# A change to a kernel

A Trainium2 kernel in Tile for eight cores. Each change is traced through the code before it is run; then its result is given, and at the end why.

## The inputs

From the reference program:

~~~python
D_MODEL = 2048
BATCH = 1
SEQ = 256
DEPTH = 1
CHUNK = 64
N_META = 16
ATT_HEADS = 16
ATT_HEAD_DIM = 128
ATT_WIDTH = ATT_HEADS * ATT_HEAD_DIM
CONV_WIDTH = D_MODEL
CONV_GROUPS = 16
CONV_K = 3
Q_BLOCK = 128
EPS = 1e-6
_IN_SIZES = (ATT_WIDTH, ATT_WIDTH, ATT_WIDTH, ATT_HEADS, ATT_WIDTH,
             CONV_WIDTH, CONV_WIDTH, CONV_WIDTH, CONV_WIDTH, D_MODEL, D_MODEL)
N_IN = 4 * ATT_WIDTH + ATT_HEADS + 4 * CONV_WIDTH + 2 * D_MODEL
kernel_name = "fox_shortconv_gated_hybrid_block"
_drawn_inputs = setup_float32
def setup_float32(seed: int = 0) -> dict:
    key = jax.random.key(0)
    ks = jax.random.split(key, 11)
    f32 = jnp.float32
    x = jax.random.normal(ks[0], (BATCH, SEQ, D_MODEL), f32)
    meta_tokens = jax.random.normal(ks[1], (N_META, D_MODEL), f32)
    norm_gain = 1.0 + 0.01 * jax.random.normal(ks[2], (DEPTH, D_MODEL), f32)
    w_in = jax.random.normal(ks[3], (DEPTH, D_MODEL, N_IN), f32) * D_MODEL ** -0.5
    b_f = (jnp.linspace(1.0, 6.0, ATT_HEADS, dtype=f32)[None, :]
           + 0.1 * jax.random.normal(ks[4], (DEPTH, ATT_HEADS), f32))
    conv_w = jax.random.normal(ks[5], (DEPTH, CONV_K, CONV_WIDTH), f32) * CONV_K ** -0.5
    w_att_o = jax.random.normal(ks[6], (DEPTH, ATT_WIDTH, D_MODEL), f32) * ATT_WIDTH ** -0.5
    w_conv_o = jax.random.normal(ks[7], (DEPTH, CONV_WIDTH, D_MODEL), f32) * CONV_WIDTH ** -0.5
    w_out = jax.random.normal(ks[8], (DEPTH, D_MODEL, D_MODEL), f32) * D_MODEL ** -0.5
    final_gain = 1.0 + 0.01 * jax.random.normal(ks[9], (D_MODEL,), f32)
    return {"x": x, "meta_tokens": meta_tokens, "norm_gain": norm_gain, "w_in": w_in,
            "b_f": b_f, "conv_w": conv_w, "w_att_o": w_att_o, "w_conv_o": w_conv_o,
            "w_out": w_out, "final_gain": final_gain}
def setup_float32(seed=0):
    import zlib
    import numpy as np
    out = dict(_drawn_inputs(seed))
    spreads = {}
    factors = {}
    for name, (base, spread) in spreads.items():
        noise = np.random.default_rng([zlib.crc32(name.encode()), seed]).standard_normal(out[name].shape)
        drawn = base * np.exp(spread * noise) if base else spread * noise
        out[name] = __import__('jax').numpy.asarray(drawn.astype(out[name].dtype))
    for name, factor in factors.items():
        out[name] = (out[name] * factor).astype(out[name].dtype)
    return out
def setup_inputs():
    return {k: jnp.asarray(v).astype(jnp.bfloat16) for k, v in setup_float32(0).items()}
~~~

## The kernel

This version passes the check below.

~~~python
import concourse.bass as bass
from concourse import mybir
from concourse.replica_groups import get_cc_xor_peer_info
from concourse.masks import make_causal_mask, make_identity, make_upper_triangular
AF = mybir.ActivationFunctionType
ALU = mybir.AluOpType
BF = mybir.dt.bfloat16
F32 = mybir.dt.float32
AX = mybir.AxisListType
D = 2048
KB = 16
NM = 16
L = 256
T = NM + L
EPS = 1e-6
OFF = dict(q=0, k=2048, v=4096, f=6144, z=6160, u=8208, gb=10256, gc=12304, zc=14352, ma=16400, mc=18448)
def input_shard_spec():
    r8 = ("core_a", "core_b", "hbm")
    return {
        "b_f": (None, r8),
        "conv_w": (None, None, r8),
        "w_att_o": (None, None, r8),
        "w_conv_o": (None, None, r8),
    }
def kernel(tc, ins, outs):
    nc = tc.nc
    out = outs[0]
    with (
        tc.sbuf_pool(name="const", bufs=1) as cp,
        tc.sbuf_pool(name="wts", bufs=1) as wp,
        tc.sbuf_pool(name="act", bufs=1) as ap_,
        tc.sbuf_pool(name="tmp", bufs=2) as tp,
        tc.tile_pool(name="dram", bufs=1, space=bass.MemoryType.DRAM) as dp,
        tc.psum_pool(name="psp", bufs=4) as psp,
        tc.psum_pool(name="psa", bufs=2) as psa,
        tc.psum_pool(name="pst", bufs=2) as pst,
    ):
        with tc.manual_schedule():
            _body(tc, nc, ins, out, cp, wp, ap_, tp, dp, psp, psa, pst)
def _body(tc, nc, ins, out, cp, wp, ap_, tp, dp, psp, psa, pst):
    ALL = [list(range(8))]
    PIECES = [(0, 128), (128, 64), (192, 64)]
    TOK = [(0, NM), (NM, 128), (NM + 128, 128)]
    x = ins["x"]
    xr = ap_.tile([128, 2, D], BF, name="xr")
    mr = ap_.tile([128, 2, 128], BF, name="mr")
    gc_rows = cp.tile([16, 128], BF, name="gc_rows")
    def load_x(eng, c):
        s = bass.ts(c, 512)
        eng.dma_start(out=xr[:, :, s], in_=x[0, :, s].rearrange("(t p) d -> p t d", p=128))
    load_x(nc.sync, 0)
    load_x(nc.sync, 1)
    nc.scalar.dma_start(out=gc_rows[:], in_=ins["norm_gain"][0].rearrange("(a b) -> a b", b=128))
    nc.scalar.preload_act_table_set("natural_log_exp_and_others")
    warm = cp.tile([128, 512], BF, name="warm", tag="sqjB")
    nc.vector.memset(warm[:], 0.0)
    wps = psa.tile([128, 512], F32, name="att")
    for i in range(7):
        nc.tensor.matmul(wps[:], lhsT=warm[:, 0:128], rhs=warm[:], start=True, stop=True)
    ident = cp.tile([128, 128], BF, name="ident")
    make_identity(nc, ident[:])
    for h in range(2):
        nc.gpsimd.dma_start(out=mr[:, h, :], in_=ins["meta_tokens"][:, bass.ts(h, 1024)].rearrange("t (k c) -> k t c", k=8))
    bfb = cp.tile([128, 2], BF, name="bfb")
    fgb = cp.tile([128, 128], BF, name="fgb")
    fgw = cp.tile([128, 256], BF, name="fgw")
    cw_rows = cp.tile([6, 128], BF, name="cw_rows")
    vs = [ap_.tile([128, 256], BF, name=f"v{i}") for i in range(3)]
    nc.gpsimd.memset(vs[0][:], 0.0)
    mm = cp.tile([128, 128], BF, name="mm")
    make_causal_mask(nc, mm[:], mask_val=-1e30)
    tri = cp.tile([128, T], BF, name="tri")
    nc.vector.memset(tri[:, 128:T], 1.0)
    make_upper_triangular(nc, tri[:, 0:128])
    msx = cp.tile([128, 3], F32, name="msx")
    nc.vector.memset(msx[:], 1.0)
    ssx = cp.tile([128, 2], F32, name="ssx")
    mhalf = cp.tile([128, 3], F32, name="mhalf")
    nc.vector.memset(mhalf[:], -0.5)
    epst = cp.tile([128, 1], F32, name="epst")
    nc.vector.memset(epst[:], EPS)
    fl = cp.tile([128, 3, 2], F32, name="fl")
    nc.vector.memset(fl[:], 0.0)
    nlp = cp.tile([128, 3, 128], BF, name="nlp")
    nc.vector.memset(nlp[:], 0.0)
    cb = cp.tile([128, T], BF, name="cb")
    nc.vector.memset(cb[:], 0.0)
    identf = cp.tile([128, 128], F32, name="identf")
    nc.vector.tensor_copy(out=identf[:], in_=ident[:])
    selv = cp.tile([128, 2], F32, name="selv")
    nc.vector.tensor_tensor(out=selv[:], in0=ident[:, 0:2], in1=ident[:, 32:34], op=ALU.add)
    nc.vector.tensor_tensor(out=selv[:], in0=selv[:], in1=ident[:, 64:66], op=ALU.add)
    sel = [cp.tile([128, 128], BF, name=f"sel{h}") for h in range(2)]
    for h in range(2):
        nc.vector.tensor_copy(out=sel[h][:], in_=selv[:, h : h + 1].to_broadcast([128, 128]))
    msel = cp.tile([128, NM], F32, name="msel")
    nc.vector.tensor_reduce(out=msel[:], in_=identf[:].rearrange("p (k t) -> p t k", k=8), op=ALU.add, axis=AX.X)
    onesb = cp.tile([128, 128], BF, name="onesb")
    nc.vector.memset(onesb[:], 1.0)
    pid = nc.sync.partition_id()
    W = {}
    win = ins["w_in"][0].rearrange("(k p) n -> p k n", p=128)
    issued = []
    def wdma(out_, in_):
        d = nc.sync.dma_start(out=out_, in_=in_)
        if len(issued) >= 3:
            tc.add_manual_dep(d.ins, issued[-3].ins.name, mybir.DependencyInfo(mybir.DependencyClass.Sync, mybir.DependencyReason.DATA), reason="weight stream depth")
        issued.append(d)
    def wtile(key, h):
        if key not in W:
            n = 258 if key == "v" else 256
            W[key] = [wp.tile([128, 8, n], BF, name=f"w_{key}{i}") for i in range(2)]
        return W[key][h]
    def load_w(key, h):
        t = wtile(key, h)
        wdma(t[:, :, 0:256], win[:, 8 * h : 8 * h + 8, bass.ds(pid * 256 + OFF[key], 256)])
        if key == "v":
            with nc.allow_non_contiguous_dma(reason="two forget columns"):
                wdma(t[:, :, 256:258], win[:, 8 * h : 8 * h + 8, bass.ds(pid * 2 + OFF["f"], 2)])
    def load_o(key, src):
        v = src[0].rearrange("(k p) n -> p k n", p=128)
        for h in range(2):
            wdma(wtile(key, h)[:], v[:, 8 * h : 8 * h + 8, :])
    for h in range(2):
        for key in ("q", "k"):
            load_w(key, h)
            if h == 0 and key == "q":
                load_x(nc.sync, 2)
                load_x(nc.sync, 3)
    nc.gpsimd.dma_start(out=bfb[:], in_=ins["b_f"][0:1, :].to_broadcast([128, 2]))
    for key in ("u", "v", "gc", "z", "gb", "zc", "ma", "mc"):
        for h in range(2):
            load_w(key, h)
        if key == "v":
            nc.gpsimd.dma_start(out=cw_rows[:], in_=ins["conv_w"][0].rearrange("j (a b) -> (j a) b", b=128))
    for h in range(2):
        wdma(fgw[:, bass.ts(h, 128)], ins["final_gain"][bass.ds(pid * 128 + 1024 * h, 128)].unsqueeze(0).to_broadcast([128, 128]))
        wdma(fgb[64 * h : 64 * h + 64, :], ins["final_gain"][bass.ds(pid * 128 + 1024 * h, 128)].unsqueeze(0).to_broadcast([64, 128]))
    load_o("ao", ins["w_att_o"])
    load_o("co", ins["w_conv_o"])
    vo = ins["w_out"][0].rearrange("(k p) n -> p k n", p=128)
    def load_wo(h, after=None):
        for g in range(2):
            wdma(wtile("wo", h)[:, :, bass.ts(g, 128)], vo[:, 8 * h : 8 * h + 8, bass.ds(pid * 128 + 1024 * g, 128)])
            if after is not None:
                tc.add_manual_dep(issued[-1].ins, after.ins.name, mybir.DependencyInfo(mybir.DependencyClass.Sync, mybir.DependencyReason.DATA), reason="exchange first")
    load_wo(0)
    xres0 = ap_.tile([128, 2, 128], BF, name="xres0")
    xres = ap_.tile([64, 2, 2, 128], BF, name="xres")
    xv = x[0].rearrange("(i t) (h c) -> t i h c", t=64, h=2)
    for g in range(2):
        nc.sync.dma_start(out=xres0[:, g, :], in_=x[0, 0:128, bass.ds(pid * 128 + 1024 * g, 128)])
        nc.sync.dma_start(out=xres[:, :, g, :], in_=xv[:, 2:4, g, bass.ds(pid * 128, 128)])
    def wk(key, kb):
        return W[key][kb // 8][:, kb % 8, :]
    gps = pst.tile([128, 16], BF, name="tr")
    nc.tensor.transpose(gps[:], gc_rows[:], ident[0:16, 0:16])
    gv = cp.tile([128, 16], F32, name="gv")
    nc.vector.tensor_copy(out=gv[:], in_=gps[:])
    hT = ap_.tile([128, KB, T], BF, name="hT")
    def meta_t():
        ps = pst.tile([128, 2, 128], BF, name="tr")
        for h in range(2):
            nc.tensor.transpose(ps[:, h, :], mr[:, h, :], ident[:])
        nc.vector.tensor_tensor(out=hT[:, :, 0:NM], in0=ps[:].rearrange("p h (k t) -> p (h k) t", k=8), in1=gv[:].unsqueeze(2).to_broadcast([128, KB, NM]), op=ALU.mult)
    def x_t(kp):
        pool, nm_ = (pst, "tr") if kp >= 2 else (psp, "proj")
        ps = pool.tile([128, 2, L], BF, name=nm_)
        for e in range(2):
            c = bass.ts(2 * kp + e, 128)
            nc.tensor.transpose(ps[:, e, 0:128], xr[:, 0, c], ident[:])
            nc.tensor.transpose(ps[:, e, 128:L], xr[:, 1, c], ident[:])
        if kp < 4:
            nc.tensor.matmul(wps[:, 0:128], lhsT=warm[:, 0:128], rhs=warm[:, 0:128], start=True, stop=True)
        if kp % 2 == 0:
            nc.vector.tensor_tensor(out=hT[:, 2 * kp : 2 * kp + 2, NM:T], in0=ps[:], in1=gv[:, 2 * kp : 2 * kp + 2].unsqueeze(2).to_broadcast([128, 2, L]), op=ALU.mult)
        else:
            for e in range(2):
                kb = 2 * kp + e
                if kb == 15:
                    nc.vector.tensor_scalar(out=hT[:, kb, NM:T], in0=ps[:, e, :], scalar1=gv[:, kb : kb + 1], scalar2=None, op0=ALU.mult)
                else:
                    nc.scalar.activation(hT[:, kb, NM:T], ps[:, e, :], AF.Copy, scale=gv[:, kb : kb + 1])
    for kp in range(4):
        if kp == 2:
            meta_t()
        x_t(kp)
    def proj(key, j, lo, n):
        ps = psp.tile([128, n], F32, name="proj")
        for kb in range(KB):
            nc.tensor.matmul(ps[:], lhsT=wk(key, kb)[:, bass.ts(j, 128)], rhs=hT[:, kb, lo : lo + n], start=(kb == 0), stop=(kb == KB - 1))
        return ps
    def f32t(n, nm):
        return tp.tile([128, n], F32, name=nm, tag="f32t", bufs=8)
    qk = [("q", 0, NM, L), ("q", 1, NM, L), ("k", 0, 0, T), ("k", 1, 0, T)]
    qkp = [psp.tile([128, n], F32, name="proj") for (_, _, _, n) in qk]
    bps = psa.tile([128, T], F32, name="att")
    def qk_half(h, i):
        (key, j, lo, n), ps = qk[i], qkp[i]
        for kb in range(8 * h, 8 * h + 8):
            nc.tensor.matmul(ps[:], lhsT=wk(key, kb)[:, bass.ts(j, 128)], rhs=hT[:, kb, lo : lo + n], start=(kb == 0), stop=(kb == KB - 1))
    qk_half(0, 0)
    x_t(4)
    x_t(5)
    qk_half(0, 1)
    x_t(6)
    x_t(7)
    junk_t = [cp.tile([128, D], BF, name="sqjA"), cp.tile([128, 256], BF, name="sqjC"), cp.tile([128, D], BF, name="sqjB")]
    ssp = cp.tile([128, 1], F32, name="ssp")
    mrf = mr[:].rearrange("p h c -> p (h c)")
    nc.vector.scalar_tensor_tensor(out=junk_t[1][:], in0=mrf, scalar=1.0, in1=mrf, op0=ALU.mult, op1=ALU.mult, accum_out=ssp[:])
    mps = psa.tile([NM, 1], F32, name="att")
    qk_half(0, 2)
    nc.tensor.matmul(mps[:], lhsT=msel[:], rhs=ssp[:], start=True, stop=True)
    qk_half(0, 3)
    qk_half(1, 0)
    qk_half(1, 1)
    dgh, dgl = {}, {}
    nc.scalar.activation(junk_t[0][:], xr[:, 0, :], AF.Square, accum_out=ssx[:, 0:1])
    nc.vector.scalar_tensor_tensor(out=junk_t[2][:], in0=xr[:, 1, :], scalar=1.0, in1=xr[:, 1, :], op0=ALU.mult, op1=ALU.mult, accum_out=ssx[:, 1:2])
    nc.vector.tensor_scalar(out=msx[0:NM, 0:1], in0=mps[:], scalar1=1.0 / D, scalar2=EPS, op0=ALU.mult, op1=ALU.add)
    nc.vector.tensor_scalar(out=msx[:, 1:3], in0=ssx[:], scalar1=1.0 / D, scalar2=EPS, op0=ALU.mult, op1=ALU.add)
    rsx = cp.tile([128, 3], F32, name="rsx")
    nc.gpsimd.tensor_tensor(out=rsx[:], in0=msx[:], in1=mhalf[:], op=ALU.pow)
    rs = {i: rsx[0 : TOK[i][1], i : i + 1] for i in range(3)}
    for i in (0, 1, 2):
        n = TOK[i][1]
        dgh[i] = cp.tile([n, n], BF, name=f"dgh{i}")
        nc.vector.tensor_scalar(out=dgh[i][:], in0=ident[0:n, 0:n], scalar1=rs[i], scalar2=None, op0=ALU.mult)
    for i in (0, 1, 2):
        n = TOK[i][1]
        dgl[i] = cp.tile([n, n], BF, name=f"dgl{i}")
        nc.vector.scalar_tensor_tensor(out=dgl[i][:], in0=ident[0:n, 0:n], scalar=rs[i], in1=dgh[i][:], op0=ALU.mult, op1=ALU.subtract)
    for b in range(3):
        o_, n_ = TOK[b]
        nc.tensor.matmul(bps[:, o_ : o_ + n_], lhsT=onesb[0:n_, :], rhs=dgh[b][:], start=True, stop=False)
        nc.tensor.matmul(bps[:, o_ : o_ + n_], lhsT=onesb[0:n_, :], rhs=dgl[b][:], start=False, stop=True)
    qk_half(1, 2)
    qk_half(1, 3)
    rsb = cp.tile([128, T], F32, name="rsb")
    nc.vector.tensor_copy(out=rsb[:], in_=bps[:])
    qT = ap_.tile([128, 2, L], BF, name="qT")
    kT = ap_.tile([128, 2, T], BF, name="kT")
    for j in range(2):
        nc.vector.scalar_tensor_tensor(out=qT[:, j, :], in0=qkp[j][:], scalar=128.0 ** -0.5, in1=rsb[:, NM:T], op0=ALU.mult, op1=ALU.mult)
    for j in range(2):
        nc.vector.tensor_tensor(out=kT[:, j, :], in0=qkp[2 + j][:], in1=rsb[:], op=ALU.mult)
    rsb2 = cp.tile([128, T], F32, name="rsb2")
    nc.vector.tensor_tensor(out=rsb2[:], in0=rsb[:], in1=rsb[:], op=ALU.mult)
    t1s = {}
    def conv_u(j):
        pu = proj("u", j, NM - 2, L + 2)
        t1s[j] = f32t(L + 2, "t1")
        nc.vector.tensor_tensor(out=t1s[j][:], in0=pu[:], in1=rsb2[:, NM - 2 : T], op=ALU.mult)
    conv_u(0)
    conv_u(1)
    for i in (0, 1, 2):
        o_, n = TOK[i]
        ps = psp.tile([128, 258], F32, name="proj")
        if i == 0:
            for kk in range(4):
                for g in range(4):
                    kb = 4 * g + kk
                    nc.tensor.matmul(ps[32 * g : 32 * g + NM, :], lhsT=hT[:, kb, 0:NM], rhs=wk("v", kb), start=(kk == 0), stop=(kk == 3))
            src = tp.tile([NM, 258], F32, name="vm", tag="f32t", bufs=8)
            nc.vector.tensor_copy(out=src[:], in_=ps[0:NM, :])
            for g in range(1, 4):
                nxt = tp.tile([NM, 258], F32, name="vm", tag="f32t", bufs=8)
                nc.vector.tensor_tensor(out=nxt[:], in0=ps[32 * g : 32 * g + NM, :], in1=src[:], op=ALU.add)
                src = nxt
        else:
            for kb in range(KB):
                nc.tensor.matmul(ps[:], lhsT=hT[:, kb, o_ : o_ + n], rhs=wk("v", kb), start=(kb == 0), stop=(kb == KB - 1))
            src = ps
        nc.vector.scalar_tensor_tensor(out=fl[0:n, i, :], in0=src[:, 256:258], scalar=rs[i], in1=bfb[0:n, :], op0=ALU.mult, op1=ALU.add)
        nc.scalar.activation(vs[i][0:n, :], src[:, 0:256], AF.Copy, scale=rs[i])
    ab = cp.tile([128, 6], F32, name="ab")
    flf = fl[:].rearrange("p a b -> p (a b)")
    nc.vector.scalar_tensor_tensor(out=ab[:], in0=flf, scalar=-1.0, in1=flf, op0=ALU.mult, op1=ALU.min)
    ex = cp.tile([128, 6], F32, name="ex")
    nc.scalar.activation(ex[:], ab[:], AF.Exp)
    lnv = cp.tile([128, 6], F32, name="lnv")
    nc.scalar.activation(lnv[:], ex[:], AF.Ln, bias=1.0)
    mx = cp.tile([128, 6], F32, name="mx")
    nc.vector.tensor_scalar(out=mx[:], in0=flf, scalar1=-1.0, scalar2=0.0, op0=ALU.mult, op1=ALU.max)
    nl = cp.tile([128, 3, 2], F32, name="nl")
    nc.vector.tensor_tensor(out=nl[:].rearrange("p a b -> p (a b)"), in0=mx[:], in1=lnv[:], op=ALU.add)
    for lo, hi, n in ((0, 1, NM), (1, 3, 128)):
        nc.vector.tensor_copy(out=nlp[0:n, lo:hi, 0:2], in_=nl[0:n, lo:hi, :])
        nc.vector.tensor_tensor(out=nlp[0:n, lo:hi, 32:34], in0=nl[0:n, lo:hi, :], in1=nlp[0:n, lo:hi, 0:2], op=ALU.subtract)
    a_mine = ap_.tile([128, 2, L], BF, name="a_mine")
    c_mine = ap_.tile([128, 2, L], BF, name="c_mine")
    a_all = ap_.tile([128, 8, 2, L], BF, name="a_all", tag="xr")
    c_all = ap_.tile([128, 8, 2, L], BF, name="c_all")
    m_mine = [ap_.tile([128, 2, n], BF, name=f"m_mine{i}") for i, (_, n) in enumerate(PIECES)]
    m_all = [wp.tile([128, 8, 2, n], BF, name=f"m_all{i}", tag=f"w_{('k0', 'k1', 'v0')[i]}") for i, (_, n) in enumerate(PIECES)]
    o_mine = [ap_.tile([128, 258 if i == 0 else 130], BF, name=f"o_mine{i}") for i in range(3)]
    o_all = [ap_.tile([128, 8, 258 if i == 0 else 130], BF, name=f"o_all{i}") for i in range(3)]
    for i in range(3):
        nc.gpsimd.memset(o_all[i][:], 0.0)
    with tc.collective(
        replica_groups=ALL,
        shared_outs=[a_all[:], c_all[:]] + [t[:] for t in m_all] + [t[:] for t in o_all],
        sems=8,
    ) as cc:
        def gather(slot, every, mine, pat):
            inc = cc.remote_dma_broadcast_einops(every, mine, remote_sem=cc.sems[slot], repeat=pat)
            cc.wait_inc(cc.sems[slot], inc, acquire=[every])
        cps = pst.tile([128, 6], BF, name="tr")
        nc.tensor.transpose(cps[:], cw_rows[:], ident[0:6, 0:6])
        cwv = cp.tile([128, 6], F32, name="cwv")
        nc.vector.tensor_copy(out=cwv[:], in_=cps[:])
        acc4 = {}
        cus = {}
        def conv_cu(j, pg):
            cu = f32t(L + 2, "cu")
            nc.vector.tensor_tensor(out=cu[:], in0=pg[:], in1=t1s[j][:], op=ALU.mult)
            cus[j] = cu
        def conv_taps(j):
            cu = cus[j]
            cw = [cwv[:, 2 * i + j : 2 * i + j + 1] for i in range(3)]
            a1 = f32t(L, "a1")
            nc.scalar.activation(a1[:], cu[:, 0:L], AF.Copy, scale=cw[0])
            a2 = f32t(L, "a2")
            nc.vector.scalar_tensor_tensor(out=a2[:], in0=cu[:, 1 : L + 1], scalar=cw[1], in1=a1[:], op0=ALU.mult, op1=ALU.add)
            a3 = f32t(L, "a3")
            nc.vector.scalar_tensor_tensor(out=a3[:], in0=cu[:, 2 : L + 2], scalar=cw[2], in1=a2[:], op0=ALU.mult, op1=ALU.add)
            acc4[j] = f32t(L, "a4")
            nc.gpsimd.tensor_tensor(out=acc4[j][:], in0=a3[:], in1=rsb[:, NM:T], op=ALU.mult)
        bias, sps, pns, sbs, nms, pes, sms = {}, {}, {}, {}, {}, {}, {}
        def att_cum():
            cum = pst.tile([128, T], F32, name="tr")
            for i in range(3):
                o_, n = TOK[i]
                nc.tensor.matmul(cum[:, o_:T], lhsT=nlp[:, i, :], rhs=tri[:, 0 : T - o_], start=(i == 0), stop=(i == 2))
            c0 = tp.tile([2, T], F32, name="c0", tag="f32t", bufs=8)
            nc.vector.tensor_copy(out=c0[:], in_=cum[32:34, :])
            c1 = tp.tile([2, T], F32, name="c1", tag="f32t", bufs=8)
            nc.vector.tensor_tensor(out=c1[:], in0=cum[0:2, :], in1=c0[:], op=ALU.add)
            nc.vector.tensor_copy(out=cb[0:2, :], in_=c1[:])
            c2 = tp.tile([2, T], F32, name="c2", tag="f32t", bufs=8)
            nc.vector.tensor_tensor(out=c2[:], in0=c1[:], in1=cb[0:2, :], op=ALU.subtract)
            nc.vector.tensor_copy(out=cb[32:34, :], in_=c2[:])
            nc.vector.tensor_tensor(out=cb[64:66, :], in0=c2[:], in1=cb[32:34, :], op=ALU.subtract)
        def att_s(h, qt):
            kn = NM + 128 * (qt + 1)
            s = psa.tile([128, T], F32, name="att")
            nc.tensor.matmul(s[:, 0:kn], lhsT=qT[:, h, bass.ts(qt, 128)], rhs=kT[:, h, 0:kn], start=True, stop=False)
            nc.tensor.matmul(s[:, 0:kn], lhsT=sel[h][:], rhs=cb[:, 0:kn], start=False, stop=False)
            nc.tensor.matmul(s[:, kn - 128 : kn], lhsT=ident[:], rhs=mm[:], start=False, stop=True)
            sps[h, qt] = s
        def att_sm1(h, qt):
            kn = NM + 128 * (qt + 1)
            s = sps[h, qt]
            nm = tp.tile([128, 1], F32, name="nm")
            nc.vector.tensor_reduce(out=nm[:], in_=s[:, 0:kn], op=ALU.max, axis=AX.X, negate=True)
            p = tp.tile([128, T], BF, name="p")
            sm = tp.tile([128, 1], F32, name="sm")
            nc.scalar.activation(p[:, 0:kn], s[:, 0:kn], AF.Exp, bias=nm[:], accum_out=sm[:])
            pes[h, qt], sms[h, qt] = p, sm
        def att_sm2(h, qt):
            kn = NM + 128 * (qt + 1)
            ri = tp.tile([128, 1], F32, name="ri")
            nc.vector.reciprocal(out=ri[:], in_=sms[h, qt][:])
            pn = ap_.tile([128, T], BF, name=f"pn{h}{qt}")
            nc.vector.tensor_scalar(out=pn[:, 0:kn], in0=pes[h, qt][:, 0:kn], scalar1=ri[:], scalar2=None, op0=ALU.mult)
            pns[h, qt] = pn
        pTs = {}
        def att_t(h, qt):
            nk = qt + 2
            tps = pst.tile([128, 3, 128], BF, name="tr")
            for i in range(nk):
                o_ = TOK[i][0]
                nc.tensor.transpose(tps[:, i, :], pns[h, qt][:, o_ : o_ + 128], ident[:])
            pT = tp.tile([128, 3, 128], BF, name="pT")
            nc.vector.tensor_copy(out=pT[:, 0:nk, :], in_=tps[:, 0:nk, :])
            pTs[h, qt] = pT
        def att_pv(h, gz):
            ops = psa.tile([128, 256], F32, name="att")
            for qt in range(2):
                for i in range(qt + 2):
                    nc.tensor.matmul(ops[:, bass.ts(qt, 128)], lhsT=vs[i][:, bass.ts(h, 128)], rhs=pTs[h, qt][:, i, :], start=(i == 0), stop=(i == qt + 1))
            nc.vector.tensor_tensor(out=a_mine[:, h, :], in0=ops[:], in1=gz[:], op=ALU.mult)
        def evac_z(ps):
            zs = f32t(L, "zs")
            nc.vector.tensor_tensor(out=zs[:], in0=ps[:], in1=rsb[:, NM:T], op=ALU.mult)
            return zs
        def silu(zs):
            sg = f32t(L, "sg")
            nc.scalar.activation(sg[:], zs[:], AF.Sigmoid)
            gz = f32t(L, "gz")
            nc.vector.tensor_tensor(out=gz[:], in0=zs[:], in1=sg[:], op=ALU.mult)
            return gz
        pg0 = proj("gc", 0, NM - 2, L + 2)
        att_cum()
        conv_cu(0, pg0)
        conv_taps(0)
        pg1 = proj("gc", 1, NM - 2, L + 2)
        conv_cu(1, pg1)
        pz0 = proj("z", 0, NM, L)
        att_s(0, 0)
        att_s(0, 1)
        att_sm1(0, 0)
        att_sm1(0, 1)
        conv_taps(1)
        zs0 = evac_z(pz0)
        att_sm2(0, 0)
        att_sm2(0, 1)
        pz1 = proj("z", 1, NM, L)
        att_s(1, 0)
        att_s(1, 1)
        att_sm1(1, 0)
        att_sm1(1, 1)
        zs1 = evac_z(pz1)
        pb0 = proj("gb", 0, NM, L)
        att_t(0, 0)
        att_t(0, 1)
        att_sm2(1, 0)
        att_sm2(1, 1)
        gz0 = silu(zs0)
        gz1 = silu(zs1)
        pb1 = proj("gb", 1, NM, L)
        att_t(1, 0)
        att_t(1, 1)
        att_pv(0, gz0)
        def conv_out(j, pb):
            o5 = f32t(L, "o5")
            nc.vector.tensor_tensor(out=o5[:], in0=pb[:], in1=acc4[j][:], op=ALU.mult)
            return o5
        o5 = [conv_out(0, pb0), conv_out(1, pb1)]
        cdone = []
        for j in range(2):
            pz = proj("zc", j, NM, L)
            if j == 0:
                att_pv(1, gz1)
                gather(0, a_all[:], a_mine[:], "R p j t -> S p R j t")
            gz = silu(evac_z(pz))
            cdone.append(nc.vector.tensor_tensor(out=c_mine[:, j, :], in0=o5[j][:], in1=gz[:], op=ALU.mult))
        gather(1, c_all[:], c_mine[:], "R p j t -> S p R j t")
        load_wo(1, cdone[1])
        sgm = {}
        sg_all = cp.tile([128, 4, L], F32, name="sg_all", tag="sqjA")
        for key in ("ma", "mc"):
            for j in range(2):
                zs = evac_z(proj(key, j, NM, L))
                sg = sg_all[:, 2 * (key == "mc") + j, :]
                nc.scalar.activation(sg, zs[:], AF.Sigmoid)
                sgm[key, j] = sg
        nc.scalar.preload_act_table_set("sqrt_and_others")
        def branch(key, every, j, o_, n):
            ps = psp.tile([128, n], F32, name="proj")
            for kb in range(KB):
                nc.tensor.matmul(ps[:], lhsT=wk(key, kb)[:, bass.ts(j, 128)], rhs=every[:, kb // 2, kb % 2, o_ : o_ + n], start=(kb == 0), stop=(kb == KB - 1))
            return ps
        def merge(i):
            o_, n = PIECES[i]
            yas = []
            for j in range(2):
                ya = branch("ao", a_all, j, o_, n)
                y1 = tp.tile([128, n], F32, name="y1", tag="y1", bufs=4)
                nc.vector.tensor_tensor(out=y1[:], in0=ya[:], in1=sgm["ma", j][:, o_ : o_ + n], op=ALU.mult)
                yas.append(y1)
            for j in range(2):
                yc = branch("co", c_all, j, o_, n)
                y2 = tp.tile([128, n], F32, name="y2", tag="y2")
                nc.vector.tensor_tensor(out=y2[:], in0=yc[:], in1=sgm["mc", j][:, o_ : o_ + n], op=ALU.mult)
                nc.vector.tensor_tensor(out=m_mine[i][:, j, :], in0=yas[j][:], in1=y2[:], op=ALU.add)
            gather(2 + i, m_all[i][:], m_mine[i][:], "R p j t -> S p R j t")
        def outp(i):
            w = 256 if i == 0 else 128
            ps = psp.tile([128, w], F32, name="proj")
            if i == 0:
                nc.tensor.matmul(ps[:], lhsT=ident[:], rhs=xres0[:].rearrange("p h c -> p (h c)"), start=True, stop=False)
                for kb in range(KB):
                    nc.tensor.matmul(ps[:], lhsT=m_all[0][:, kb // 2, kb % 2, :], rhs=wk("wo", kb), start=False, stop=(kb == KB - 1))
            else:
                for g in range(2):
                    nc.tensor.matmul(ps[64 * g : 64 * g + 64, :], lhsT=ident[0:64, 0:64], rhs=xres[:, i - 1, g, :], start=True, stop=False)
                for kb in range(KB):
                    for g in range(2):
                        nc.tensor.matmul(ps[64 * g : 64 * g + 64, :], lhsT=m_all[i][:, kb // 2, kb % 2, :], rhs=wk("wo", kb)[:, bass.ts(g, 128)], start=False, stop=(kb == KB - 1))
            junk = tp.tile([128, w], F32, name="rj", tag="rj")
            sso = tp.tile([128, 1], F32, name="sso")
            nc.scalar.activation(junk[:], ps[:], AF.Square, accum_out=sso[:])
            nc.vector.tensor_tensor(out=o_mine[i][:, 0:w], in0=ps[:], in1=(fgw if i == 0 else fgb)[:], op=ALU.mult)
            nc.vector.tensor_copy(out=o_mine[i][:, w : w + 1], in_=sso[:])
            nc.vector.tensor_tensor(out=o_mine[i][:, w + 1 : w + 2], in0=sso[:], in1=o_mine[i][:, w : w + 1], op=ALU.subtract)
            nc.scalar.activation(o_all[i][:, 0, :], o_mine[i][:], AF.Copy)
        def send_out():
            for arm in tc.SwitchCoreId([mybir.EngineType.Pool]):
                rank = arm.logical % 8
                base = arm.logical - rank
                total = 0
                for r in range(1, 8):
                    total += bin(get_cc_xor_peer_info(base + r, r, node_id_4=arm.node_id_4).peer_dma_mask).count("1")
                for i in range(3):
                    if rank:
                        to = get_cc_xor_peer_info(arm.logical, rank, node_id_4=arm.node_id_4)
                        cc.remote_dma(o_all[i][:, rank, :], o_mine[i][:], remote_sem=cc.sems[5 + i], pid=to.peer_pid, routing_id=to.peer_routing_id, dma_engine_mask=to.peer_dma_mask)
                    else:
                        cc.wait_inc(cc.sems[5 + i], total, acquire=[o_all[i][:]])
        sqs = {}
        def norm_a(i):
            st = tp.tile([128, 1], F32, name="st")
            if i == 0:
                nc.vector.tensor_reduce(out=st[:], in_=o_all[0][:, :, 256:258], op=ALU.add, axis=AX.XY)
            else:
                sj = tp.tile([128, 8, 2], F32, name="sj")
                for g in range(2):
                    hs = slice(64 * g, 64 * g + 64)
                    nc.vector.scalar_tensor_tensor(out=sj[hs, :, :], in0=o_all[i][0:64, :, 128:130], scalar=1.0, in1=o_all[i][64:128, :, 128:130], op0=ALU.mult, op1=ALU.add, accum_out=st[hs, :])
            sqs[i] = tp.tile([128, 1], F32, name="fsq")
            nc.scalar.activation(sqs[i][:], st[:], AF.Sqrt, scale=1.0 / D, bias=epst[:])
        def norm_b(i):
            o_, n = PIECES[i]
            rf = tp.tile([128, 1], F32, name="rf")
            nc.vector.reciprocal(out=rf[:], in_=sqs[i][:])
            if i == 0:
                fo = ap_.tile([128, 2, 8, 128], BF, name="fo0", tag="xr")
                for g in range(2):
                    nc.vector.tensor_scalar(out=fo[:, g, :, :], in0=o_all[0][:, :, bass.ts(g, 128)], scalar1=rf[:], scalar2=None, op0=ALU.mult)
                nc.sync.dma_start(out=out[0, 0:128, :], in_=fo[:].rearrange("p h r c -> p (h r c)"))
            else:
                fo = wp.tile([128, 8, 128], BF, name=f"fo{i}", tag=f"w_{('q0', 'q1', 'u0')[i]}")
                nc.vector.tensor_scalar(out=fo[:], in0=o_all[i][:, :, 0:128], scalar1=rf[:], scalar2=None, op0=ALU.mult)
                nc.sync.dma_start(out=out[0, o_ : o_ + n, :].rearrange("t (h c) -> h t c", h=2), in_=fo[:].rearrange("p r c -> p (r c)"))
        merge(0)
        merge(1)
        merge(2)
        outp(0)
        outp(1)
        outp(2)
        send_out()
        norm_a(0)
        norm_b(0)
        norm_a(1)
        norm_b(1)
        norm_a(2)
        norm_b(2)
~~~

## The check

Each version is built for the chip and then run in the instruction-level simulator with its race detector on. The run must end, and the outputs must be finite and agree with the reference within bounds. A version can fail by a data race, a semaphore race, a deadlock, NaN or inf, wrong values, a read of memory that it has not written, or a refusal by the build. The simulator fills memory that was never written with NaN and refuses most reads of bytes that still belong to an earlier tile. Tile gives a tile its slot at its first write; tiles of one tag take their slots in the order in which the code first writes them, while other ready work may be reordered; a deadlock over slots is found when the kernel is built.

## Change 1, to the kernel above

~~~diff
--- before.py
+++ after.py
@@ -49,18 +49,17 @@
         s = bass.ts(c, 512)
         eng.dma_start(out=xr[:, :, s], in_=x[0, :, s].rearrange("(t p) d -> p t d", p=128))
     load_x(nc.sync, 0)
-    load_x(nc.sync, 1)
+    for c in range(1, 4):
+        load_x(nc.sync, c)
     nc.scalar.dma_start(out=gc_rows[:], in_=ins["norm_gain"][0].rearrange("(a b) -> a b", b=128))
     nc.scalar.preload_act_table_set("natural_log_exp_and_others")
     warm = cp.tile([128, 512], BF, name="warm", tag="sqjB")
     nc.vector.memset(warm[:], 0.0)
     wps = psa.tile([128, 512], F32, name="att")
-    for i in range(7):
+    for i in range(5):
         nc.tensor.matmul(wps[:], lhsT=warm[:, 0:128], rhs=warm[:], start=True, stop=True)
     ident = cp.tile([128, 128], BF, name="ident")
     make_identity(nc, ident[:])
-    for h in range(2):
-        nc.gpsimd.dma_start(out=mr[:, h, :], in_=ins["meta_tokens"][:, bass.ts(h, 1024)].rearrange("t (k c) -> k t c", k=8))
     bfb = cp.tile([128, 2], BF, name="bfb")
     fgb = cp.tile([128, 128], BF, name="fgb")
     fgw = cp.tile([128, 256], BF, name="fgw")
@@ -71,6 +70,8 @@
     make_causal_mask(nc, mm[:], mask_val=-1e30)
     tri = cp.tile([128, T], BF, name="tri")
     nc.vector.memset(tri[:, 128:T], 1.0)
+    for h in range(2):
+        nc.gpsimd.dma_start(out=mr[:, h, :], in_=ins["meta_tokens"][:, bass.ts(h, 1024)].rearrange("t (k c) -> k t c", k=8))
     make_upper_triangular(nc, tri[:, 0:128])
     msx = cp.tile([128, 3], F32, name="msx")
     nc.vector.memset(msx[:], 1.0)
@@ -121,12 +122,14 @@
         v = src[0].rearrange("(k p) n -> p k n", p=128)
         for h in range(2):
             wdma(wtile(key, h)[:], v[:, 8 * h : 8 * h + 8, :])
-    for h in range(2):
-        for key in ("q", "k"):
-            load_w(key, h)
-            if h == 0 and key == "q":
-                load_x(nc.sync, 2)
-                load_x(nc.sync, 3)
+    for key in ("q", "k"):
+        t = wtile(key, 0)
+        for e in range(2):
+            es = bass.ts(e, 4)
+            d = nc.sync.dma_start(out=t[:, es, :], in_=win[:, es, bass.ds(pid * 256 + OFF[key], 256)])
+        issued.append(d)
+    for key in ("q", "k"):
+        load_w(key, 1)
     nc.gpsimd.dma_start(out=bfb[:], in_=ins["b_f"][0:1, :].to_broadcast([128, 2]))
     for key in ("u", "v", "gc", "z", "gb", "zc", "ma", "mc"):
         for h in range(2):
@@ -164,13 +167,13 @@
             nc.tensor.transpose(ps[:, h, :], mr[:, h, :], ident[:])
         nc.vector.tensor_tensor(out=hT[:, :, 0:NM], in0=ps[:].rearrange("p h (k t) -> p (h k) t", k=8), in1=gv[:].unsqueeze(2).to_broadcast([128, KB, NM]), op=ALU.mult)
     def x_t(kp):
-        pool, nm_ = (pst, "tr") if kp >= 2 else (psp, "proj")
+        pool, nm_ = (pst, "tr") if kp >= 4 else (psp, "proj")
         ps = pool.tile([128, 2, L], BF, name=nm_)
         for e in range(2):
             c = bass.ts(2 * kp + e, 128)
             nc.tensor.transpose(ps[:, e, 0:128], xr[:, 0, c], ident[:])
             nc.tensor.transpose(ps[:, e, 128:L], xr[:, 1, c], ident[:])
-        if kp < 4:
+        if kp < 6:
             nc.tensor.matmul(wps[:, 0:128], lhsT=warm[:, 0:128], rhs=warm[:, 0:128], start=True, stop=True)
         if kp % 2 == 0:
             nc.vector.tensor_tensor(out=hT[:, 2 * kp : 2 * kp + 2, NM:T], in0=ps[:], in1=gv[:, 2 * kp : 2 * kp + 2].unsqueeze(2).to_broadcast([128, 2, L]), op=ALU.mult)
@@ -181,10 +184,10 @@
                     nc.vector.tensor_scalar(out=hT[:, kb, NM:T], in0=ps[:, e, :], scalar1=gv[:, kb : kb + 1], scalar2=None, op0=ALU.mult)
                 else:
                     nc.scalar.activation(hT[:, kb, NM:T], ps[:, e, :], AF.Copy, scale=gv[:, kb : kb + 1])
-    for kp in range(4):
-        if kp == 2:
+    for kp in range(8):
+        x_t(kp)
+        if kp == 5:
             meta_t()
-        x_t(kp)
     def proj(key, j, lo, n):
         ps = psp.tile([128, n], F32, name="proj")
         for kb in range(KB):
@@ -195,26 +198,23 @@
     qk = [("q", 0, NM, L), ("q", 1, NM, L), ("k", 0, 0, T), ("k", 1, 0, T)]
     qkp = [psp.tile([128, n], F32, name="proj") for (_, _, _, n) in qk]
     bps = psa.tile([128, T], F32, name="att")
-    def qk_half(h, i):
+    def qk_part(i, lo_, hi_):
         (key, j, lo, n), ps = qk[i], qkp[i]
-        for kb in range(8 * h, 8 * h + 8):
+        for kb in range(lo_, hi_):
             nc.tensor.matmul(ps[:], lhsT=wk(key, kb)[:, bass.ts(j, 128)], rhs=hT[:, kb, lo : lo + n], start=(kb == 0), stop=(kb == KB - 1))
-    qk_half(0, 0)
-    x_t(4)
-    x_t(5)
-    qk_half(0, 1)
-    x_t(6)
-    x_t(7)
+    for i0 in (0, 2):
+        for lo_ in (0, 4):
+            for i in (i0, i0 + 1):
+                qk_part(i, lo_, lo_ + 4)
+    qk_part(0, 8, 16)
     junk_t = [cp.tile([128, D], BF, name="sqjA"), cp.tile([128, 256], BF, name="sqjC"), cp.tile([128, D], BF, name="sqjB")]
     ssp = cp.tile([128, 1], F32, name="ssp")
     mrf = mr[:].rearrange("p h c -> p (h c)")
     nc.vector.scalar_tensor_tensor(out=junk_t[1][:], in0=mrf, scalar=1.0, in1=mrf, op0=ALU.mult, op1=ALU.mult, accum_out=ssp[:])
     mps = psa.tile([NM, 1], F32, name="att")
-    qk_half(0, 2)
     nc.tensor.matmul(mps[:], lhsT=msel[:], rhs=ssp[:], start=True, stop=True)
-    qk_half(0, 3)
-    qk_half(1, 0)
-    qk_half(1, 1)
+    qk_part(1, 8, 16)
+    qk_part(2, 8, 16)
     dgh, dgl = {}, {}
     nc.scalar.activation(junk_t[0][:], xr[:, 0, :], AF.Square, accum_out=ssx[:, 0:1])
     nc.vector.scalar_tensor_tensor(out=junk_t[2][:], in0=xr[:, 1, :], scalar=1.0, in1=xr[:, 1, :], op0=ALU.mult, op1=ALU.mult, accum_out=ssx[:, 1:2])
@@ -235,8 +235,7 @@
         o_, n_ = TOK[b]
         nc.tensor.matmul(bps[:, o_ : o_ + n_], lhsT=onesb[0:n_, :], rhs=dgh[b][:], start=True, stop=False)
         nc.tensor.matmul(bps[:, o_ : o_ + n_], lhsT=onesb[0:n_, :], rhs=dgl[b][:], start=False, stop=True)
-    qk_half(1, 2)
-    qk_half(1, 3)
+    qk_part(3, 8, 16)
     rsb = cp.tile([128, T], F32, name="rsb")
     nc.vector.tensor_copy(out=rsb[:], in_=bps[:])
     qT = ap_.tile([128, 2, L], BF, name="qT")
@@ -466,7 +465,7 @@
                 nc.vector.tensor_tensor(out=y2[:], in0=yc[:], in1=sgm["mc", j][:, o_ : o_ + n], op=ALU.mult)
                 nc.vector.tensor_tensor(out=m_mine[i][:, j, :], in0=yas[j][:], in1=y2[:], op=ALU.add)
             gather(2 + i, m_all[i][:], m_mine[i][:], "R p j t -> S p R j t")
-        def outp(i):
+        def outp_mm(i):
             w = 256 if i == 0 else 128
             ps = psp.tile([128, w], F32, name="proj")
             if i == 0:
@@ -479,12 +478,18 @@
                 for kb in range(KB):
                     for g in range(2):
                         nc.tensor.matmul(ps[64 * g : 64 * g + 64, :], lhsT=m_all[i][:, kb // 2, kb % 2, :], rhs=wk("wo", kb)[:, bass.ts(g, 128)], start=False, stop=(kb == KB - 1))
+            return ps
+        def outp_evac(i, ps):
+            w = 256 if i == 0 else 128
             junk = tp.tile([128, w], F32, name="rj", tag="rj")
             sso = tp.tile([128, 1], F32, name="sso")
             nc.scalar.activation(junk[:], ps[:], AF.Square, accum_out=sso[:])
             nc.vector.tensor_tensor(out=o_mine[i][:, 0:w], in0=ps[:], in1=(fgw if i == 0 else fgb)[:], op=ALU.mult)
             nc.vector.tensor_copy(out=o_mine[i][:, w : w + 1], in_=sso[:])
             nc.vector.tensor_tensor(out=o_mine[i][:, w + 1 : w + 2], in0=sso[:], in1=o_mine[i][:, w : w + 1], op=ALU.subtract)
+        def outp(i):
+            outp_evac(i, outp_mm(i))
+        def keep_own(i):
             nc.scalar.activation(o_all[i][:, 0, :], o_mine[i][:], AF.Copy)
         def send_out():
             for arm in tc.SwitchCoreId([mybir.EngineType.Pool]):
@@ -511,29 +516,41 @@
                     nc.vector.scalar_tensor_tensor(out=sj[hs, :, :], in0=o_all[i][0:64, :, 128:130], scalar=1.0, in1=o_all[i][64:128, :, 128:130], op0=ALU.mult, op1=ALU.add, accum_out=st[hs, :])
             sqs[i] = tp.tile([128, 1], F32, name="fsq")
             nc.scalar.activation(sqs[i][:], st[:], AF.Sqrt, scale=1.0 / D, bias=epst[:])
+        fos, rfs = {}, {}
+        def norm_r(i):
+            rfs[i] = tp.tile([128, 1], F32, name="rf")
+            nc.vector.reciprocal(out=rfs[i][:], in_=sqs[i][:])
+        def norm_0(g):
+            if not fos:
+                fos[0] = ap_.tile([128, 2, 8, 128], BF, name="fo0", tag="xr")
+            o_, i_ = fos[0][:, g, :, :], o_all[0][:, :, bass.ts(g, 128)]
+            if g == 0:
+                nc.scalar.activation(o_, i_, AF.Copy, scale=rfs[0][:])
+            else:
+                nc.vector.tensor_scalar(out=o_, in0=i_, scalar1=rfs[0][:], scalar2=None, op0=ALU.mult)
+            nc.sync.dma_start(out=out[0, 0:128, bass.ts(g, 1024)], in_=o_.rearrange("p r c -> p (r c)"))
         def norm_b(i):
             o_, n = PIECES[i]
-            rf = tp.tile([128, 1], F32, name="rf")
-            nc.vector.reciprocal(out=rf[:], in_=sqs[i][:])
-            if i == 0:
-                fo = ap_.tile([128, 2, 8, 128], BF, name="fo0", tag="xr")
-                for g in range(2):
-                    nc.vector.tensor_scalar(out=fo[:, g, :, :], in0=o_all[0][:, :, bass.ts(g, 128)], scalar1=rf[:], scalar2=None, op0=ALU.mult)
-                nc.sync.dma_start(out=out[0, 0:128, :], in_=fo[:].rearrange("p h r c -> p (h r c)"))
-            else:
-                fo = wp.tile([128, 8, 128], BF, name=f"fo{i}", tag=f"w_{('q0', 'q1', 'u0')[i]}")
-                nc.vector.tensor_scalar(out=fo[:], in0=o_all[i][:, :, 0:128], scalar1=rf[:], scalar2=None, op0=ALU.mult)
-                nc.sync.dma_start(out=out[0, o_ : o_ + n, :].rearrange("t (h c) -> h t c", h=2), in_=fo[:].rearrange("p r c -> p (r c)"))
+            norm_r(i)
+            fo = wp.tile([128, 8, 128], BF, name=f"fo{i}", tag=f"w_{('q0', 'q1', 'u0')[i]}")
+            nc.vector.tensor_scalar(out=fo[:], in0=o_all[i][:, :, 0:128], scalar1=rfs[i][:], scalar2=None, op0=ALU.mult)
+            nc.sync.dma_start(out=out[0, o_ : o_ + n, :].rearrange("t (h c) -> h t c", h=2), in_=fo[:].rearrange("p r c -> p (r c)"))
         merge(0)
         merge(1)
         merge(2)
         outp(0)
         outp(1)
-        outp(2)
+        keep_own(0)
+        ps2 = outp_mm(2)
         send_out()
         norm_a(0)
-        norm_b(0)
+        norm_r(0)
+        outp_evac(2, ps2)
+        keep_own(1)
+        norm_0(1)
+        norm_0(0)
         norm_a(1)
+        keep_own(2)
         norm_b(1)
         norm_a(2)
         norm_b(2)
~~~

### Trace

1. Hunks in order.
 - Input loads: `xr` chunks 1 to 3 are issued at once, the warm-up goes from 7 to 5 matmuls on `wps`, and the `mr` DMAs move behind the causal mask on GpSimd.
 - Weight loads: `q` and `k` half 0 become two DMAs each, with one entry in `issued` per key.
 - `x_t`: pool split at kp 4, filler matmuls to kp 5; all eight trips run before q/k, with `meta_t` after kp 5.
 - `qk_half` becomes `qk_part`: same four `proj` tiles, new kb ranges.
 - `outp` is split into `outp_mm` and `outp_evac`; the copy into slot 0 of `o_all[i]` becomes `keep_own`.
 - `norm_b` for piece 0 becomes `norm_r` and `norm_0(g)`: tag `xr`, one output DMA per half.
 - Tail: `outp_mm(2)`, `send_out()`, norm 0, then `outp_evac(2, ps2)`, with `keep_own(1)` and `keep_own(2)` later still.

2. Who writes `mr` before its first read? The two GpSimd DMAs fill h = 0 and 1. The first reads are the transposes in `meta_t()` and `mrf` in the `scalar_tensor_tensor`, both later in the text. Tile orders a read behind an earlier DMA write by semaphore. `make_upper_triangular` beside them touches only `tri`. Closed.

3. Does the split weight load cover its tile? For e = 0, `es` is 0:4; for e = 1 it is 4:8. Source and destination are both [128, 4, 256], and together they cover the 8 blocks of half 0. After the loop `issued` has 2 entries. `load_w("q", 1)` sees 2 and adds no dependency; `load_w("k", 1)` sees 3 and depends on `issued[-3]`, the second `q` piece. The unlisted e = 0 DMAs are still tracked as writers of the tile. The throttle alone changes, so the data is complete.

4. Can the `x_t` tiles starve the q/k tiles? A [128, 2, 256] bf16 tile is 1024 bytes per partition, within a 2 KiB bank. Trips kp = 0..3 take the four `proj` slots and each is drained by its hT write. Trips 4, 5, `meta_t`, 6 and 7 rotate through the two `tr` slots after `gps`, each drained by Vector or Scalar operations that wait for no later tile. The four `qkp` tiles are first written in `qk_part(0, 0, 4)` and its successors, once kp 0..3 are evacuated. No cycle appears.

5. Does the `att` tag, with two slots, block? `wps` has the first slot until the kp = 5 filler matmul. `mps` is first written after `qk_part(0, 8, 16)` and takes the second. `bps` is first written at the `onesb` matmuls and takes the slot of `wps`, whose accesses have ended. No tile needs a slot whose release depends on it.

6. Do the q/k accumulations stay whole? For i0 = 0 the order is tile 0 kb 0..3, tile 1 kb 0..3, tile 0 kb 4..7, tile 1 kb 4..7; i0 = 2 repeats it for k; then each tile gets kb 8..15. Every tile sees 0 first with `start` and 15 last with `stop`. The groups interleave in different banks, and the Trainium skill's PSUM page limits the clearing by a first matmul to its own bank. `hT[:, kb, 0:NM]` for k is written by `meta_t`, which precedes q/k. Values are unchanged.

7. Is `norm_0` legal and placed right? `fo0` is allocated at g = 1, the first call, and reused at g = 0. g = 0 is a Scalar Copy with a [128,1] scale, g = 1 a Vector operation; both read SBUF and write SBUF. The DMAs cover columns 1024:2048 and 0:1024, and within each the order is r*128 + c, as in the single DMA replaced. `a_all`, the earlier `xr` tile, is last read in `merge(2)`. `rf` has two slots, and `rfs[0]` is last read before `rfs[2]` is written. Closed.

8. Do the delayed `keep_own` copies precede their reads? `keep_own(0)` precedes `norm_a(0)`, `keep_own(1)` precedes `norm_a(1)`, `keep_own(2)` precedes `norm_a(2)`. The peers write slots 1 to 7 of `o_all`, as `o_all[i][:, rank, :]` with nonzero rank, so slot 0 is not shared with them. On rank 0 these copies come after the acquire of the whole tile, which orders them.

9. The tail's main question: are all three `o_mine` tiles written before `send_out()` reads them? The writers are in `outp_evac`: `out=o_mine[i][:, 0:w]`, then columns `w : w + 1` and `w + 1 : w + 2`. The reader is `cc.remote_dma(o_all[i][:, rank, :], o_mine[i][:], ...)` inside `for i in range(3)`. For i = 0, `outp(0)` calls `outp_evac(0, ...)` earlier: written, 258 columns. For i = 1, `outp(1)` does the same: 130 columns. For i = 2, only `ps2 = outp_mm(2)` precedes, and it writes `ps`, a PSUM tile. `outp_evac(2, ps2)` stands after `send_out()`, `norm_a(0)` and `norm_r(0)`.

10. Could another line write `o_mine[2]` sooner? The tile comes from `o_mine = [ap_.tile(...) ...]` with its own name, and the memset loop beside it covers `o_all[i]` alone. No other line names it as an output. Could the tracking turn the later write into a producer for the send? Dependencies follow the order in which instructions are traced: a read traced first has no earlier write to wait for, and the later write is ordered behind the read. Each of the seven ranks with `if rank:` true therefore sends 130 columns that nothing has written, from a tile whose slot is given only at its first write.

11. What would follow downstream? Rank 0 would receive those bytes in slots 1 to 7 of `o_all[2]`, and `norm_a(2)` and `norm_b(2)` would consume them for tokens 192 to 255. Unwritten SBUF holds NaN in the simulator, so E would be the later symptom; the faulty read comes before it. A hang would need an edge from the send to `outp_evac(2)`, which the traced order does not create.

12. Weighing: the front part, PSUM rotation, accumulation groups and the split output all close. The send of `o_mine[2]` ahead of its only writers depends on no timing and occurs on every schedule. The forecast is a read of memory never written, met at the remote DMA of piece 2. Less likely is a builder complaint about the tile without a slot, or a stall over it.

Verdict before the run: it reads memory that it has not written, or goes out of bounds (chance of passing: 5 in 100).

### Result

The version read memory that it had not written, or went out of bounds.

~~~text
concourse.bass_interp.WorkerFailure: Worker process crashed during simulation: 2 (exit code 1), 5 (exit code 1), 6 (exit code 1), 7 (exit code 1), 8 (exit code 1)
Worker 2 raised RuntimeError: Attempt to read data for sbuf tensor o_mine2_564 (id: 101) accessed memory that's uninitialized
(The other workers' errors are in this exception's `raised`, and on stderr.)
~~~

## Why change 1 failed

Another version passed the same check. Against the failing version:

~~~diff
--- before.py
+++ after.py
@@ -491,14 +491,14 @@
             outp_evac(i, outp_mm(i))
         def keep_own(i):
             nc.scalar.activation(o_all[i][:, 0, :], o_mine[i][:], AF.Copy)
-        def send_out():
+        def send_out(which):
             for arm in tc.SwitchCoreId([mybir.EngineType.Pool]):
                 rank = arm.logical % 8
                 base = arm.logical - rank
                 total = 0
                 for r in range(1, 8):
                     total += bin(get_cc_xor_peer_info(base + r, r, node_id_4=arm.node_id_4).peer_dma_mask).count("1")
-                for i in range(3):
+                for i in which:
                     if rank:
                         to = get_cc_xor_peer_info(arm.logical, rank, node_id_4=arm.node_id_4)
                         cc.remote_dma(o_all[i][:, rank, :], o_mine[i][:], remote_sem=cc.sems[5 + i], pid=to.peer_pid, routing_id=to.peer_routing_id, dma_engine_mask=to.peer_dma_mask)
@@ -542,10 +542,11 @@
         outp(1)
         keep_own(0)
         ps2 = outp_mm(2)
-        send_out()
+        send_out((0, 1))
         norm_a(0)
         norm_r(0)
         outp_evac(2, ps2)
+        send_out((2,))
         keep_own(1)
         norm_0(1)
         norm_0(0)
~~~

The message names `o_mine2_564`, the tile `o_mine[2]`. Its only writers are in `outp_evac`: `o_mine[i][:, 0:w]`, then the columns at `w` and `w + 1`, 130 columns for piece 2.

Change 1 calls `ps2 = outp_mm(2)`, which fills only a PSUM tile, then `send_out()`. That function runs `for i in range(3)`, so on nonzero ranks `cc.remote_dma(o_all[i][:, rank, :], o_mine[i][:], ...)` takes `o_mine[2]` as its source. `outp_evac(2, ps2)` is traced only afterwards. A traced read waits for writes traced before it, and there are none, so the send reads unwritten bytes on any schedule. The rule comes from the code and from Tile's order of tracing; the message confirms the tile. In the first kernel `outp(2)` stood before `send_out()`.

`for i in which:` with `send_out((0, 1))`, and `send_out((2,))` after `outp_evac(2, ps2)`, cures it: the send now has a producer to wait for.

A chip would be harmed too (not run): the send takes whatever SBUF held, rank 0 normalises and stores it for tokens 192 to 255, and the later write comes too late.

The trace in hindsight. Step 9 decided it, and step 10 closed the two escapes: no other writer, and no dependency on a later write.

Step 8 is false in "On rank 0 these copies come after the acquire of the whole tile". `keep_own(0)` stands before `send_out()`, so only `keep_own(1)` and `keep_own(2)` follow the acquire. That copy is still harmless, since it writes slot 0 and the peers write slots 1 to 7.

The result settles step 12's remaining doubt: the build accepted the kernel and the simulator stopped at the read. Steps 3 to 7 are borne out by the other version, which passed; for the chip that settles nothing.

To carry over. When a function that computes and evacuates is split so that later work can be placed between the halves, check for every index of a looped send that the half that writes its source is called before the send.
